# A change to a kernel

A Trainium2 kernel in Tile. Each change is traced through the code before it is run; then its result is given, and at the end why.

## The inputs

From the reference program:

~~~python
D_MODEL = 1024
BATCH = 1
SEQ = 512
DEPTH = 1
GRID_W = 64
CTX_LEN = 256
NA_HEAD_DIM = 64
N_NA_HEADS = (D_MODEL // 2) // NA_HEAD_DIM
NA_WIDTH = N_NA_HEADS * NA_HEAD_DIM
NA_WIN_H = 8
NA_WIN_W = 16
NA_QBLOCK_W = 16
NA_KSPAN_W = NA_QBLOCK_W + NA_WIN_W
ROPE_BASE = 10000.0
HG_DK = 128
HG_DV = 128
N_HG_HEADS = (D_MODEL // 2) // HG_DV
HG_KEY_WIDTH = N_HG_HEADS * HG_DK
HG_WIDTH = N_HG_HEADS * HG_DV
HG_CHUNK = 32
MIX_WIDTH = NA_WIDTH + HG_WIDTH
IN_COLS = 3 * NA_WIDTH + 3 * HG_KEY_WIDTH + 2 * HG_WIDTH
N_EXPERTS = 16
EC_CAPACITY_FACTOR = 2
D_EXPERT = ((8 * D_MODEL // 3 + 63) // 64) * 64
RMS_EPS = 1e-6
kernel_name = 'hybrid_na_hgrn2_ec_diffusion_block'
_drawn_inputs = setup_inputs
def setup_inputs(seed: int = 0) -> dict:
    key = jax.random.key(seed)
    ks = jax.random.split(key, 19)
    nrm = jax.random.normal
    d = D_MODEL
    f32 = jnp.float32
    return {
        'x': nrm(ks[0], (BATCH, SEQ, d), f32),
        'c': nrm(ks[1], (BATCH, d), f32),
        'ctx': nrm(ks[2], (BATCH, CTX_LEN, d), f32),
        'c_ctx': nrm(ks[3], (d,), f32),
        'w_mod': 0.5 * d ** -0.5 * nrm(ks[4], (DEPTH, d, 6 * d), f32),
        'b_mod': 0.01 * nrm(ks[5], (DEPTH, 6 * d), f32),
        'g_pre1': 1.0 + 0.05 * nrm(ks[6], (DEPTH, d), f32),
        'g_post1': 1.0 + 0.05 * nrm(ks[7], (DEPTH, d), f32),
        'g_pre2': 1.0 + 0.05 * nrm(ks[8], (DEPTH, d), f32),
        'g_post2': 1.0 + 0.05 * nrm(ks[9], (DEPTH, d), f32),
        'w_in': d ** -0.5 * nrm(ks[10], (DEPTH, d, IN_COLS), f32),
        'w_out': MIX_WIDTH ** -0.5 * nrm(ks[11], (DEPTH, MIX_WIDTH, d), f32),
        'na_rpb': 0.1 * nrm(ks[12], (DEPTH, N_NA_HEADS, 2 * NA_WIN_H - 1, 2 * NA_WIN_W - 1), f32),
        'hg_lb_logits': 0.5 * nrm(ks[13], (DEPTH + 1, HG_KEY_WIDTH), f32),
        'hg_norm': 1.0 + 0.05 * nrm(ks[14], (DEPTH, HG_DV), f32),
        'w_router': d ** -0.5 * nrm(ks[15], (DEPTH, d, N_EXPERTS), f32),
        'w_gate': d ** -0.5 * nrm(ks[16], (DEPTH, N_EXPERTS, d, D_EXPERT), f32),
        'w_up': d ** -0.5 * nrm(ks[17], (DEPTH, N_EXPERTS, d, D_EXPERT), f32),
        'w_down': D_EXPERT ** -0.5 * nrm(ks[18], (DEPTH, N_EXPERTS, D_EXPERT, d), f32),
    }
def setup_inputs(seed=0):
    import zlib
    import numpy as np
    out = dict(_drawn_inputs(seed))
    spreads = {}
    factors = {'g_post2': 3.807, 'na_rpb': 3.149}
    for name, (base, spread) in spreads.items():
        noise = np.random.default_rng([zlib.crc32(name.encode()), seed]).standard_normal(out[name].shape)
        drawn = base * np.exp(spread * noise) if base else spread * noise
        out[name] = jnp.asarray(drawn.astype(out[name].dtype))
    for name, factor in factors.items():
        out[name] = (out[name] * factor).astype(out[name].dtype)
    return out
~~~

## The kernel

This version passes the check below. Parts that the changes do not touch are left out, as marked.

~~~python
from contextlib import ExitStack
import numpy as np
import concourse.bass as bass
import concourse.tile as tile
from concourse import mybir
from concourse._compat import with_exitstack
F32 = mybir.dt.float32
F32R = mybir.dt.float32r
BF16 = mybir.dt.bfloat16
U32 = mybir.dt.uint32
I32 = mybir.dt.int32
AF = mybir.ActivationFunctionType
OP = mybir.AluOpType
PSUM = bass.MemoryType.PSUM
D = 1024
KT = D // 128
SEQ = 512
CTX = 256
NT = SEQ + CTX
GW = 64
NCB = 4
HG = 4
CH = 32
NE = 16
CAP = 64
DE = 2752
EPS = 1e-6
BIG = 1e30
COLS = {"qn": 0, "kn": 512, "vn": 1024, "qh": 1536, "zf": 2048, "zb": 2560, "ih": 3072, "gh": 3584}
C_ID = 0
C_IOTA = 128
C_WIN = C_IOTA + 64
C_RC = C_WIN + 96
# ... lines 34 to 40 left out
def constants():
# ... lines 42 to 47 left out
    pos = np.where((dd < 32)[:, None], (t // GW)[None, :], (t % GW)[None, :]).astype(np.float32)
# ... lines 49 to 53 left out
    for v, (j, c0) in enumerate(((0, 0), (1, 8), (3, 32))):
# ... lines 55 to 61 left out
    same = s // CH == k // CH
# ... lines 63 to 78 left out
    return np.stack(m, axis=1).astype(np.float32)
# ... lines 80 to 83 left out
def moe_block(ctx: ExitStack, tc: tile.TileContext, I, out, dbg=None):
    nc = tc.nc
    dbg = dbg or {}
    V, S, G, T = nc.vector, nc.scalar, nc.gpsimd, nc.tensor
    def pool(name, bufs=1, side=None, space=None):
        kw = {"reuse_waits": "tile"}
# ... lines 90 to 100 left out
    def big(shape, name, dt=F32):
        return heap.tile(list(shape), dt, name=name, tag="h8", bufs=NSLOT)
    ps = ctx.enter_context(tc.tile_pool(name="ps", bufs=1, space=PSUM))
    def pst(shape, tag, bufs):
        return ps.tile(list(shape), F32, name=tag, tag=tag, bufs=bufs)
    def mmt(shape=(128, 512)):
        return pst(shape, "mm", 2)
    def aux(shape=(128, 512)):
        return pst(shape, "aux", 4)
    def otl(shape=(128, 512)):
        return pst(shape, "o", 2)
    side, side2 = [], []
    def tick(n=1, of=side):
        for _ in range(n):
            while of:
                try:
                    next(of[0])
                    break
                except StopIteration:
                    of.pop(0)
    def slot(n=3):
# ... lines 122 to 128 left out
    cst_cm, cst = pool("cst", side="left")
    cc = cst.tile([128, C_RC], F32, name="cc")
# ... lines 131 to 133 left out
    ident = cc[:, C_ID:C_ID + 128]
    pm05 = cst.tile([128, 8], F32, name="pm05")
# ... lines 136 to 152 left out
    def rnorm_of(ss0, ss1, rs):
        V.tensor_scalar(rs, ss0, ss1, D * EPS, op0=OP.add, op1=OP.add)
        G.tensor_tensor(rs, rs, pm05[:, 0:1], op=OP.pow)
    def rstd_of(ss, rs, n, of=D):
# ... lines 157 to 160 left out
    def load_x(i):
# ... lines 162 to 164 left out
        src = I["x"][i * 128:(i + 1) * 128, :] if i < 4 else I["ctx"][(i - 4) * 128:(i - 3) * 128, :]
# ... lines 166 to 176 left out
    def load(u):
        if u < len(ulist):
            name, half = ulist[u]
            c0 = COLS[name] + 256 * half
# ... lines 181 to 202 left out
    junk = ep.tile([128, D], F32, name="junk")
    def mean_x(i):
        S.activation(junk, xt[i], AF.Square, accum_out=ss[:, i:i + 1])
# ... lines 206 to 225 left out
    xT = ep.tile([128, KT, NT], F32, name="xT")
# ... lines 227 to 233 left out
    def turned(i, g, on_s):
        dst = xT[:, 4 * g:4 * g + 4, i * 128:(i + 1) * 128]
# ... lines 236 to 299 left out
        for n, (wx, hx) in enumerate(((0, 0), (1, 0), (0, 1))):
# ... lines 301 to 382 left out
    modd = dram([2, 4, 512], F32, name="modd")
# ... lines 384 to 408 left out
    mixh = big((128, HG, 4, 128), "mixh")
# ... lines 410 to 414 left out
    for half in range(2):
# ... lines 416 to 418 left out
    at = []
# ... lines 420 to 432 left out
    def hgrn_head(h, fks, q, v):
        X = {}
# ... lines 435 to 507 left out
        for d in range(2):
# ... lines 509 to 511 left out
            for t2 in range(2):
                pX = aux((128, 2, 192))
# ... lines 514 to 522 left out
        for d in range(2):
            x = X[d]
            pT = aux((128, 3, 128))
# ... lines 526 to 528 left out
            for t in range(2):
                T.transpose(pT2[:, t], x["kd"][:, 512 + 128 * t:640 + 128 * t], ident)
            x["kT"] = kT = gp.tile([128, 5, 128], F32, name="kT", bufs=1)
            S.activation(kT[:, 0:3], pT, AF.Copy)
            S.activation(kT[:, 3:5], pT2, AF.Copy)
            yield
            pS = aux((128, 4, 128))
            T.matmul(pS[:, 3], kT[:, 3], v[:, 4], start=True, stop=False)
            T.matmul(pS[:, 3], kT[:, 4], v[:, 5], start=False, stop=True)
            for n, t in enumerate(order[d][:3]):
# ... lines 539 to 541 left out
            for n in range(3):
                a, b = order[d][n], order[d][n + 1]
                V.scalar_tensor_tensor(st[:, b], st[:, a], x["dt"][:, a:a + 1], pS[:, n], op0=OP.mult, op1=OP.add)
            yield
        both = t2k("both", (128, 4, 128))
        V.tensor_add(both, at[0], at[1])
        po = otl((128, 4, 128))
        for t in range(4):
            T.matmul(po[:, t], both[:, t], v[:, t], start=(t == 0), stop=False, skip_group_check=True)
            for d in range(2):
                x = X[d]
                T.matmul(po[:, t], x["qt"][:, t * 128:(t + 1) * 128], x["st"][:, t], start=False, stop=(d == 1),
                         skip_group_check=True)
        yield
# ... lines 556 to 558 left out
        for t in range(4):
            S.activation(y[:, t], po[:, t], AF.Square, accum_out=so[:, t:t + 1])
        rstd_of(so, ro, 4, 128)
        for t in range(4):
            V.scalar_tensor_tensor(y[:, t], po[:, t], ro[:, t:t + 1], gate[:, t, h], op0=OP.mult, op1=OP.mult)
        if "hg" in dbg:
            nc.sync.dma_start(dbg["hg"][:, h * 128:(h + 1) * 128].rearrange("(t p) c -> p t c", p=128), y)
        yield
        pY = aux((128, 512))
        for t in range(4):
            T.transpose(pY[:, t * 128:(t + 1) * 128], y[:, t], ident)
        dst, src = block_order(mixh[:, h], pY)
        V.tensor_copy(dst, src)
        yield
    def hgrn_pair(pr, fk, qs, vs):
        S.preload_act_table_set("natural_log_exp_and_others")
        for f in range(2):
            yield from hgrn_head(2 * pr + f, [fk[0][f], fk[1][f]], qs[f], vs[:, :, f * 128:(f + 1) * 128])
    for pr in range(2):
# ... lines 578 to 580 left out
        for f in range(2):
            q = gp.tile([128, 4, 128], F32, name="q", bufs=4)
            p = feat(w, f, 0, 512)
            S.activation(q, p.rearrange("p (t c) -> p t c", t=4), AF.Copy)
            qs.append(q)
# ... lines 586 to 589 left out
        for t2 in range(3):
            p = mmt((128, 2, 256))
# ... lines 592 to 596 left out
        for d in range(2):
            w = begin(u)
            u += 1
            for f in range(2):
                k_ = gp.tile([128, NT], F32, name="fk", bufs=4)
                for t0, t1 in ((0, 512), (512, 768)):
                    p = feat(w, f, t0, t1)
                    S.activation(k_[:, t0:t1], p, AF.Sigmoid)
                    if t0:
                        tick(1)
# ... lines 607 to 609 left out
                V.tensor_scalar(k_, k_, omlb[:, h:h + 1], lb[:, h:h + 1], op0=OP.mult, op1=OP.add)
                fk[d].append(k_)
        side.append(hgrn_pair(pr, fk, qs, vs))
# ... lines 613 to 616 left out
    def rope(src, tile2):
        t1 = tile2("rp1")
        t2 = tile2("rp2")
        V.stream_shuffle(t2, src, mask=swap)
        V.tensor_mul(t1, src, rc)
        G.tensor_mul(t2, t2, rsn)
        return t1, t2
    krot = big((128, 4, 512), "krot")
    kvc = big((128, 2, 4, 256), "kvc")
    kctx = kvc[:, 0]
    vc = kvc[:, 1].rearrange("p a b -> p (a b)").rearrange("p (t f) -> p t f", t=2)
    for half in range(2):
        w = begin(u)
        u += 1
        for f in range(2):
            hp = 2 * half + f
            p = feat(w, f, 0, 512)
            t1, t2 = rope(p, t2k)
            G.tensor_add(krot[:, hp], t1, t2)
            slot()
            p = feat(w, f, 512, 768)
            S.activation(kctx[:, hp], p, AF.Copy)
            tick(1)
    vd = dram([8, 8, 8, 512], F32, name="vd")
    vnat = big((128, 4, 512), "vnat")
    for half in range(2):
        w = begin(u)
        u += 1
        for t2 in range(3):
            p = mmt((128, 2, 256))
            for i in range(2):
                toks(w, (2 * t2 + i) * 128, p[:, i])
            c = slice(256 * half, 256 * half + 256)
            if t2 < 2:
                V.tensor_copy(vnat[:, 2 * t2:2 * t2 + 2, c], p)
            else:
                S.activation(vc[:, :, c], p, AF.Copy)
            slot()
    for t in range(4):
        for i in range(2):
            nc.sync.dma_start(vd[:, 2 * t + i], vnat[64 * i:64 * i + 64, t])
    vnat = None
    drain()
    gate = None
    close(g_cm)
    k_cm, keep = pool("keep", side="right")
    bef = keep.tile([128, 7, 128], BF16, name="bef")
    nc.gpsimd.dma_start(bef, I["bef"])
    before = [bef[:, 3 - j:7 - j].rearrange("p b c -> p (b c)") for j in range(4)]
    n_cm, np_ = pool("na", side="right")
    ve = big((128, 4, 512), "ve")
    vo = big((128, 3, 512), "vo")
    vblk = vd.rearrange("b r c f -> (b r c) f")
    nc.sync.dma_start(ve, vblk.rearrange("(m p) f -> p m f", p=128))
    nc.sync.dma_start(vo, vblk[64:448].rearrange("(m p) f -> p m f", p=128))
    def wout(k2):
        raw = big((128, 2, D), "woraw")
        nc.sync.dma_start(raw, I["w_out"][k2])
        hi = big((128, 2, D), "wohi", F32R)
        lo = big((128, 2, D), "wolo", F32R)
        for i in range(8):
            k, c = i // 4, slice(256 * (i % 4), 256 * (i % 4) + 256)
            S.activation(hi[:, k, c], raw[:, k, c], AF.Copy)
            V.tensor_sub(lo[:, k, c], raw[:, k, c], hi[:, k, c].bitcast(F32))
# ... lines 681 to 694 stand in the diff
        for f in range(2):
            hp = 2 * half + f
            p = feat(w, f, 0, 512)
            qs_ = n2k("qsc")
            S.activation(qs_, p, AF.Copy, scale=-0.125)
            t1, t2 = rope(qs_, n2k)
            a1, a2, a3 = (a.rearrange("p (r j q) -> p r j q", r=8, j=4) for a in (t1, t2, qs_))
            for j in range(4):
                dst = qb[j // 2][:, hp, 0, j % 2].rearrange("p (r q) -> p r q", q=16)
                G.tensor_add(dst, a1[:, :, j], a2[:, :, j])
# ... lines 705 to 887 stand in the diff
        for i, j in enumerate(rows):
            a = affs[:, j, e:e + 1]
            q = 256 * (i % 2) if n == 128 else 0
            junk = full[:, q:q + n]
            V.tensor_scalar(junk, row[:, c0:c1], a, 0.0, op0=OP.is_gt, op1=OP.add,
                            accum_out=rk[:, j, part:part + 1])
            junk = full[:, q + 128:q + 256] if n == 128 else junk
            V.scalar_tensor_tensor(junk, row[:, c0:c1], a, before[j][:, c0:c1], op0=OP.is_equal, op1=OP.mult,
                                   accum_out=rk[:, j, part + 1:part + 2])
    def spread(e, row, j0, j1):
        for j in range(j0, j1):
            T.transpose(row[:, j * 128:(j + 1) * 128], affs[:, j, e:e + 1].to_broadcast([128, 128]), ident)
    first = {}
    def ranks_first(part):
        if part == 0:
            first["row"] = otl()
            first["rk"] = keep.tile([128, 4, 4], F32, name="rk4")
            spread(0, first["row"], 0, 3)
# ... lines 906 to 947 stand in the diff
    def one_hot(hot, rk, i, j0=0, j1=4):
        n = j1 - j0
        rt = mp.tile([128, 4], F32, name="rt", bufs=2)
# ... lines 951 to 985 stand in the diff
                row, rk = first["row"], first["rk"]
                spread(e, row, 3, 4)
                ranks(e, row, rk, [3], 0, 384, 0)
# ... lines 989 to 994 stand in the diff
                rk = mp.tile([128, 4, 2], F32, name="rk", bufs=2)
                spread(e, row, 0, 4)
                ranks(e, row, rk, range(4), 0, 512, 0)
                one_hot(hot, rk, i)
            yield
            if e0 == 0:
                for _ in range(2 * i):
                    yield
                gather_one(i)
                yield
        if e0:
            yield from gather()
        pg = aux((128, 2))
        for j in range(4):
            T.matmul(pg, hot[:, j], affs[:, j, e0:e0 + 2], start=(j == 0), stop=(j == 3))
        V.tensor_copy(gt, pg)
        pT = aux()
        for j in range(4):
            T.transpose(pT[:, j * 128:(j + 1) * 128], hot[:, j].rearrange("p i c -> p (i c)"), ident)
        S.activation(back, pT, AF.Copy)
# ... lines 1015 to 1021 stand in the diff
            yield
            pg = aux((128, 1))
            for j in range(4):
                T.matmul(pg, hot2[:, j], affs[:, j, NE - 1:NE], start=(j == 0), stop=(j == 3))
            V.tensor_copy(gt2, pg)
            pT = aux()
            for j in range(4):
                T.transpose(pT[:, j * 128:(j + 1) * 128], hot2[:, j].rearrange("p i c -> p (i c)"), ident)
            S.activation(back2, pT, AF.Copy)
    cuts = [(c, min(512, DE - c)) for c in range(0, DE, 512)]
    def expert(e, xT, y, i):
        xe = [xT[:, k, i] for k in range(KT)]
        hid = mp.tile([128, 22, CAP], F32, name="hidT", bufs=1)
        def turn(c, n, sl):
            f0 = c // 128
            pT = aux((128, 4, CAP))
            nf = n // 128
            for f in range(nf):
                T.transpose(pT[:, f], sl[:, f * 128:f * 128 + 128], ident[0:64, 0:64])
            V.tensor_copy(hid[:, f0:f0 + nf], pT[:, 0:nf])
        late = None
        for ci, (c, n) in enumerate(cuts):
            ws = [], []
            for k4, m_ in ((0, 0), (0, 1), (1, 0), (1, 1)):
                nm, t = ("w_gate", "w_up")[m_], ws[m_]
                if n < 256:
                    if k4 == 0:
                        w = big((128, KT, n), nm) if e else keep.tile([128, KT, n], F32, name="wk", bufs=2)
                        nc.sync.dma_start(w, I["w_gu2"][e, m_])
                        t += [w[:, 0:4], w[:, 4:8]]
                else:
                    if c == 0 and nm == "w_gate" and e != 1:
                        w = keep.tile([128, 4, 512], F32, name="wk", bufs=2)
                    elif (c, nm, k4) in ((1536, "w_up", 0), (1536, "w_up", 1), (2048, "w_gate", 0)):
                        w = mp.tile([128, 4, 512], F32, name="wx", bufs=3)
                    else:
                        w = big((128, 4, 512), nm)
                    nc.sync.dma_start(w, I["w_gu"][e, ci, m_, k4])
                    t.append(w)
            p = mmt()
            for k in range(KT):
                for g in range(2):
                    T.matmul(p[64 * g:64 * g + 64, 0:n], xe[k], ws[g][k // 4][:, k % 4, 0:n],
                             start=(k == 0), stop=(k == KT - 1))
            if late:
                turn(*late)
            sl = mp.tile([64, 512], F32, name="sl", bufs=1)
# ... lines 1069 to 1073 left out
            tick(3 if e == NE - 1 else 1)
        if e == NE - 1:
            yield from down_last(hid, late, turn)
            return
        pd = otl()
        for f0 in range(0, 22, 2):
            w = big((128, 2, D), "w_down")
            if f0 < 20:
                nc.sync.dma_start(w, I["w_dn"][e, f0 // 2])
            else:
                w = w.rearrange("p k c -> p (k c)")[:, 0:1536]
                nc.sync.dma_start(w, I["w_dn2"][e])
            for f in range(2):
                for g in range(2):
                    if f0 + f == 21:
                        r, ww = slice(64 * g, 64 * g + 64), w[:, 1024:1536]
                    else:
                        r, ww = slice(0, 128), (w[:, f] if f0 < 20 else w)[:, g * 512:(g + 1) * 512]
# ... lines 1092 to 1095 left out
            if f0 % 4 == 2:
                tick()
        yield
        for g in range(2):
            S.activation(y[i * CAP:(i + 1) * CAP, g * 512:(g + 1) * 512], pd[64 * g:64 * g + 64], AF.Copy)
    pieces = [(0, 512), (512, 256), (768, 256)]
    def down_last(hid, late, turn):
        for q, (c0, nc_) in enumerate(pieces):
            pd = otl()
            step = 2048 // nc_
            for f0 in range(0, 20, step):
                f1 = min(f0 + step, 20)
                m, end = (f1 - f0) * nc_, f1 == 20 and nc_ < 512
                w = big((128, 2048), "w_down")
                nc.sync.dma_start(w[:, 0:m + end * nc_ * 3 // 2], I[f"w_dl{q}"][:, f0 * nc_:f1 * nc_ + end * nc_ * 3 // 2])
                ends_ = w[:, m:]
                if f1 == 20 and not end:
                    ends_ = big((128, 2048), "w_down")
                    nc.sync.dma_start(ends_[:, 0:nc_ * 3 // 2], I[f"w_dl{q}"][:, 20 * nc_:20 * nc_ + nc_ * 3 // 2])
                for f in range(f0, f1 if f1 < 20 else 22):
                    g = f % 2
                    if f == 21:
                        for g in range(2):
                            r, h = slice(64 * g, 64 * g + 64), nc_ // 2
# ... lines 1120 to 1123 left out
                if q == 0 and f0 == 4:
                    turn(*late)
                    drain()
                    side.append(preload())
                tick(1 + (q > 0))
            yield pd[:, 0:nc_]
    def parts(dst, src, gate_):
        S.activation(dst[0], src, AF.Copy, scale=gate_)
        V.scalar_tensor_tensor(dst[1], src, gate_, dst[0].bitcast(F32), op0=OP.mult, op1=OP.subtract)
    def add_rows(j, n, back, yn):
        p = mmt()
        for i in range(2):
            T.matmul(p, back[:, j * 128:(j + 1) * 128], yn[i], start=(i == 0), stop=(i == 1))
        return acc[j][:, n * 512:(n + 1) * 512], p
    def scatter(e0, back, gt, y, r=slice(0, 2 * CAP)):
        if not acc:
            acc2 = [big((128, 2, D), f"acc{i}") for i in range(2)]
            acc.extend(acc2[j // 2][:, j % 2] for j in range(4))
        yy = big((128, 2, 2, 512), "yy", F32R)
        for n in range(2):
            for i in range(2):
                q = slice(i * CAP, (i + 1) * CAP)
                if q.stop <= r.stop:
                    parts([yy[q, 0, n], yy[q, 1, n]], y[q, n * 512:(n + 1) * 512], gt[q, i:i + 1])
        yield
        for j in range(4):
            for n in range(2):
                a, p = add_rows(j, n, back[r], [yy[r, 0, n], yy[r, 1, n]])
                if e0 == 0:
                    V.tensor_copy(a, p)
                else:
                    V.tensor_add(a, a, p)
            yield
    sel = []
    s0 = select(0, sel)
    for _ in range(2):
        next(s0)
# ... lines 1161 to 1167 stand in the diff
        if e0 + 2 < NE:
            side.append(select(e0 + 2, sel))
            for _ in expert(e0 + 1, xT, y, 1):
                pass
            drain()
            side.append(scatter(e0, back, gt, y))
    side.append(scatter(NE - 2, back, gt, y, slice(0, CAP)))
    xT2, back2, gt2 = sel.pop(0)
    g2 = big((128, 2, D), "g2")[:, 0]
    gain(g2, 3)
    sums = mp.tile([128, 4, 4], F32, name="sums")
    o = big((128, 2, D), "o0"), big((128, 2, D), "o1")
    o = [o[j // 2][:, j % 2] for j in range(4)]
    yl = big((128, 2, D), "yl", F32R)
    ends = []
    def preload():
        for j in range(4):
            ends.append(aux((128, 256)))
            T.matmul(ends[j], ident, acc[j][:, 768:1024], start=True, stop=False)
            yield
    def totals(q, c):
        for j in range(4):
            p = mmt((128, c.stop - c.start))
            for i in range(2):
                T.matmul(p, back2[:, j * 128:(j + 1) * 128], yl[:, i, c], start=(i == 0), stop=(i == 1))
            a = acc[j][:, c]
            V.tensor_add(a, a, p)
            S.activation(o[j][:, c], a, AF.Square, accum_out=sums[:, j, q:q + 1])
            G.tensor_mul(a, a, g2[:, c])
            if q:
                V.tensor_scalar(sums[:, j, 3:4], sums[:, j, 0:1], sums[:, j, 1:2], D * EPS, op0=OP.add, op1=OP.add)
            yield
    for q, pd in enumerate(expert(NE - 1, xT, None, 1)):
        if q:
            drain()
        c = slice(pieces[q][0], sum(pieces[q]))
        parts([yl[:, 0, c], yl[:, 1, c]], pd, gt2)
        if q < 2:
            side.append(totals(q, c))
# ... lines 1207 to 1209 left out
    rsl = mp.tile([128, 4], F32, name="rsl")
    for j in range(4):
        S.activation(o[j][:, c], ends[j], AF.Square, accum_out=sums[:, j, 2:3])
        if j % 2:
            r = rsl[:, j - 1:j + 1]
            V.tensor_add(r, sums[:, j - 1:j + 1, 2], sums[:, j - 1:j + 1, 3])
            G.tensor_tensor(r, r, pm05[:, 0:2], op=OP.pow)
    a, b, c = slice(0, 512), slice(512, 768), slice(768, 1024)
    for j in range(4):
        r = rsl[:, j:j + 1]
        rows = slice(j * 128, (j + 1) * 128)
        S.activation(o[j][:, b], acc[j][:, b], AF.Copy, scale=r)
        G.tensor_add(o[j][:, b], o[j][:, b], res[j][:, b])
        V.scalar_tensor_tensor(o[j][:, c], ends[j], r, g2[:, c], op0=OP.mult, op1=OP.mult)
        V.scalar_tensor_tensor(o[j][:, a], acc[j][:, a], r, res[j][:, a], op0=OP.mult, op1=OP.add)
        (V if j > 1 else G).tensor_add(o[j][:, c], o[j][:, c], res[j][:, c])
# ... lines 1226 to 1231 left out
def layout(x, c, ctx, c_ctx, w_mod, b_mod, g_pre1, g_post1, g_pre2, g_post2, w_in, w_out, na_rpb,
           hg_lb_logits, hg_norm, w_router, w_gate, w_up, w_down):
# ... lines 1234 to 1246 left out
    rpb = rp[:, start[:, None] + np.arange(272)[None, :]].transpose(1, 0, 2)
# ... lines 1248 to 1250 left out
    gu = np.stack([w_gate, w_up], axis=1)
    w_gu = tiles(gu[..., :2560].reshape(NE, 2, 2, 4, 128, 5, 512), 0, 5, 1, 2, 4, 3, 6)
    w_gu2 = tiles(gu[..., 2560:].reshape(NE, 2, 8, 128, 192), 0, 1, 3, 2, 4)
    w_dn = tiles(w_down[:, :2560].reshape(NE, 10, 2, 128, D), 0, 1, 3, 2, 4)
    last = w_down[:, 2688:].reshape(NE, 64, 2, 512).transpose(0, 2, 1, 3).reshape(NE, 128, 512)
    w_dn2 = np.concatenate([w_down[:, 2560:2688], last], axis=2)
    wl = w_down[NE - 1]
    w_dl = {}
    for q, (c0, n) in enumerate(((0, 512), (512, 256), (768, 256))):
        wq = wl[:, c0:c0 + n]
        w_dl[f"w_dl{q}"] = np.concatenate([
            wq[:2560].reshape(20, 128, n).transpose(1, 0, 2).reshape(128, 20 * n), wq[2560:2688],
            wq[2688:].reshape(64, 2, n // 2).transpose(1, 0, 2).reshape(128, n // 2)], axis=1)
    return {
        "w_gu": w_gu, "w_gu2": w_gu2, "w_dn": w_dn[:NE - 1], "w_dn2": w_dn2[:NE - 1], **w_dl,
        "w_mod1": tiles(w_mod[:, :2048].reshape(4, 2, 128, 2, 2, 512), 4, 0, 2, 1, 3, 5),
        "w_mod2": tiles(w_mod[:, 2048:].reshape(8, 128, 2, 2048), 2, 0, 1, 3),
        "x": x[0], "xb": x[0][token_order()], "ctx": ctx[0], "small": small, "rows": rows, "rpb": rpb,
        "hg_norm": np.asarray(hg_norm),
        "w_in": tiles(np.asarray(w_in)[0].reshape(8, 128, 16, 256), 2, 1, 0, 3),
        "w_out": tiles(np.asarray(w_out)[0].reshape(4, 2, 128, D), 0, 2, 1, 3),
        "w_router": np.asarray(w_router)[0], "consts": constants(), "bef": earlier(),
    }
def kernel(**inputs):
# ... lines 1275 to 1282 left out
    out = nc.dram_tensor("out_0_dram", (SEQ, D), F32, kind="ExternalOutput").ap()
# ... lines 1284 to 1289 left out
    return full.reshape(1, SEQ, D)
~~~

## The check

Each version is built for the chip and then run in the instruction-level simulator with its race detector on. The run must end, and the outputs must be finite and agree with the reference within bounds. A version can fail by a data race, a semaphore race, a deadlock, NaN or inf, wrong values, a read of memory that it has not written, or a refusal by the build. The simulator fills memory that was never written with NaN and refuses most reads of bytes that still belong to an earlier tile. Tile gives a tile its slot at its first write; tiles of one tag take their slots in the order in which the code first writes them, while other ready work may be reordered; a deadlock over slots is found when the kernel is built.

## Change 1, to the kernel above

~~~diff
--- before.py
+++ after.py
@@ -681,14 +681,87 @@
         return hi, lo
     def outproj(p, lhs, w, n):
         m = 0
-        for wx, lx in ((0, 0), (1, 0), (0, 1)):
-            for k in range(4):
-                T.matmul(p, lhs[lx][:, k], w[k // 2][wx][:, k % 2, n * 512:(n + 1) * 512],
-                         start=(m == 0), stop=(m == 11))
-                m += 1
+        for k2 in range(2):
+            for wx, lx in ((0, 0), (1, 0), (0, 1)):
+                for k in range(2):
+                    T.matmul(p, lhs[lx][:, 2 * k2 + k], w[k2][wx][:, k, n * 512:(n + 1) * 512],
+                             start=(m == 0), stop=(m == 11))
+                    m += 1
     qb = [big((128, 4, 2, 2, 128), f"qb{i}") for i in range(2)]
     def n2k(name):
-        return np_.tile([128, 512], F32, name=name, tag="s", bufs=5)
+        return np_.tile([128, 512], F32, name=name, tag="s", bufs=6)
+    rpb = np_.tile([128, 8, 272], F32, name="rpb")
+    nc.sync.dma_start(rpb, I["rpb"])
+    wr = np_.tile([128, KT, NE], F32, name="wr")
+    nc.sync.dma_start(wr, I["w_router"].rearrange("(k p) e -> p k e", p=128))
+    biases = [np_.tile([128, 512], F32, name=f"bias{i}") for i in range(2)]
+    for b in biases:
+        G.memset(b[:, 256:512], 0.0)
+    vt = [[ve[:, 0], ve[:, 1]], [vo[:, 0], vo[:, 1]], [vo[:, 1], vo[:, 2]], [ve[:, 2], ve[:, 3]]]
+    pos = {}
+    def att_a(j, hp):
+        c0 = (0, 8, 24, 32)[j]
+        off = (16, 8, 8, 0)[j]
+        var = (0, 1, 1, 2)[j]
+        win = cc[:, C_WIN + 32 * var:C_WIN + 32 * var + 32]
+        pa = [slice(64 * g, 64 * g + 64) for g in range(2)]
+        for g in range(2):
+            G.tensor_sub(biases[g][:, 0:256].rearrange("p (b r c) -> p r b c", b=4, r=8),
+                         win[:, None, :].to_broadcast([128, 8, 32]).rearrange("p r (b c) -> p r b c", c=8),
+                         rpb[:, 2 * hp + g, off:off + 256].rearrange("p (r b c) -> p r b c", r=8, b=4))
+        p = [aux(), aux()]
+        kw = krot[:, hp].rearrange("p (r b c) -> p b r c", r=8, b=8)[:, c0 // 8:c0 // 8 + 4]
+        for g in range(2):
+            T.matmul(p[g][:, 0:256], qb[j // 2][pa[g], hp, 0, j % 2], kw[pa[g]], start=True, stop=True)
+        for g in range(2):
+            T.matmul(p[g][:, 256:512], qb[j // 2][pa[g], hp, 1, j % 2], kctx[pa[g], hp], start=True, stop=True)
+        r = []
+        for g in range(2):
+            s = n2k("s")
+            mn = np_.tile([128, 4], F32, name="mn", bufs=8)
+            V.tensor_tensor_reduce(out=s, in0=p[g], in1=biases[g], op0=OP.add, op1=OP.min, scale=1.0, scalar=3e38,
+                                   accum_out=mn[:, 1:2])
+            S.activation(s, s, AF.Exp, scale=-1.0, bias=mn[:, 1:2], accum_out=mn[:, 2:3])
+            r.append((s, mn))
+        return r
+    def att_n(s, mn):
+        V.reciprocal(mn[:, 3:4], mn[:, 2:3])
+        V.tensor_scalar(s, s, mn[:, 3:4], None, op0=OP.mult)
+    def att_b(s):
+        pT = aux((128, 4, 128))
+        for i in range(4):
+            T.transpose(pT[:, i], s[:, i * 128:(i + 1) * 128], ident)
+        sT = np_.tile([128, 4, 128], F32, name="sT", bufs=4)
+        S.activation(sT, pT, AF.Copy)
+        return sT
+    def att_c(j, hp, sT):
+        if hp == 0:
+            pos[j] = otl((128, 4, 128))
+        for i in range(4):
+            vv = vt[j][i] if i < 2 else vc[:, i - 2]
+            for g in range(2):
+                T.matmul(pos[j][64 * g:64 * g + 64, hp], vv[:, hp * 128 + g * 64:hp * 128 + g * 64 + 64], sT[g][:, i],
+                         start=(i == 0), stop=(i == 3))
+    def attention():
+        units = [(j, hp) for j in range(4) for hp in range(4)]
+        A, B = {}, {}
+        for n in range(len(units) + 3):
+            if n < len(units):
+                A[n] = att_a(*units[n])
+            if 0 <= n - 1 < len(units):
+                for a in A[n - 1]:
+                    att_n(*a)
+            if 0 <= n - 2 < len(units):
+                B[n - 2] = [att_b(a[0]) for a in A.pop(n - 2)]
+            if n >= 3:
+                j, hp = units[n - 3]
+                att_c(j, hp, B.pop(n - 3))
+                done(j, hp)
+            yield
+    mhi = big((128, HG, 4, 128), "mhi", F32R)
+    mlo = big((128, HG, 4, 128), "mlo", F32R)
+    wo = []
+    att = attention()
     for half in range(2):
         w = begin(u)
         u += 1
@@ -705,183 +778,168 @@
             for i in range(2):
                 dst = qb[i][:, hp, 1].rearrange("p j (r q) -> p r j q", q=16)
                 S.activation(dst, a3[:, :, 2 * i:2 * i + 2], AF.Copy)
+            if half:
+                next(att)
+            else:
+                for h in (2 * f, 2 * f + 1):
+                    S.activation(mhi[:, h], mixh[:, h], AF.Copy)
+                    V.tensor_sub(mlo[:, h], mixh[:, h], mhi[:, h].bitcast(F32))
+        if half == 0:
+            mixh = None
+            wo.append(wout(2))
     tab = rc = rsn = None
-    rpb = np_.tile([128, 8, 272], F32, name="rpb")
-    nc.sync.dma_start(rpb, I["rpb"])
-    wr = np_.tile([128, KT, NE], F32, name="wr")
-    nc.sync.dma_start(wr, I["w_router"].rearrange("(k p) e -> p k e", p=128))
-    mhi = big((128, HG, 4, 128), "mhi", F32R)
-    mlo = big((128, HG, 4, 128), "mlo", F32R)
-    for h in range(HG):
-        S.activation(mhi[:, h], mixh[:, h], AF.Copy)
-        V.tensor_sub(mlo[:, h], mixh[:, h], mhi[:, h].bitcast(F32))
-    mixh = None
+    wo.append(wout(3))
     res2 = [big((128, 2, D), f"res{i}") for i in range(2)]
     res = [res2[j // 2][:, j % 2] for j in range(4)]
-    def out_state(mhi, mlo):
-        wo = [wout(2), wout(3)]
+    def out_state(mhi, mlo, wo):
         for j in range(4):
             for n in range(2):
                 p = mmt()
                 outproj(p, (mhi[:, :, j], mlo[:, :, j]), wo, n)
                 S.activation(res[j][:, n * 512:(n + 1) * 512], p, AF.Copy)
                 yield
-    side.append(out_state(mhi, mlo))
-    mhi = mlo = None
-    affs = cst.tile([128, 4, NE], F32, name="affs")
-    vt = [[ve[:, 0], ve[:, 1]], [vo[:, 0], vo[:, 1]], [vo[:, 1], vo[:, 2]], [ve[:, 2], ve[:, 3]]]
-    pos = {}
-    biases = [np_.tile([128, 512], F32, name=f"bias{i}") for i in range(2)]
-    for b in biases:
-        G.memset(b[:, 256:512], 0.0)
-    def att_a(j, h):
-        c0 = (0, 8, 24, 32)[j]
-        off = (16, 8, 8, 0)[j]
-        var = (0, 1, 1, 2)[j]
-        win = cc[:, C_WIN + 32 * var:C_WIN + 32 * var + 32]
-        hp, pa = h // 2, slice(64 * (h % 2), 64 * (h % 2) + 64)
-        bias = biases[h % 2]
-        G.tensor_sub(bias[:, 0:256].rearrange("p (b r c) -> p r b c", b=4, r=8),
-                     win[:, None, :].to_broadcast([128, 8, 32]).rearrange("p r (b c) -> p r b c", c=8),
-                     rpb[:, h, off:off + 256].rearrange("p (r b c) -> p r b c", r=8, b=4))
-        p = aux()
-        kw = krot[pa, hp].rearrange("p (r b c) -> p b r c", r=8, b=8)[:, c0 // 8:c0 // 8 + 4]
-        T.matmul(p[:, 0:256], qb[j // 2][pa, hp, 0, j % 2], kw, start=True, stop=True)
-        T.matmul(p[:, 256:512], qb[j // 2][pa, hp, 1, j % 2], kctx[pa, hp], start=True, stop=True)
-        s = n2k("s")
-        mn = np_.tile([128, 4], F32, name="mn", bufs=4)
-        V.tensor_tensor_reduce(out=s, in0=p, in1=bias, op0=OP.add, op1=OP.min, scale=1.0, scalar=3e38,
-                               accum_out=mn[:, 1:2])
-        S.activation(s, s, AF.Exp, scale=-1.0, bias=mn[:, 1:2], accum_out=mn[:, 2:3])
-        return s, mn
-    def att_n(s, mn):
-        V.reciprocal(mn[:, 3:4], mn[:, 2:3])
-        V.tensor_scalar(s, s, mn[:, 3:4], None, op0=OP.mult)
-    def att_b(s):
-        pT = aux((128, 4, 128))
-        for i in range(4):
-            T.transpose(pT[:, i], s[:, i * 128:(i + 1) * 128], ident)
-        sT = np_.tile([128, 4, 128], F32, name="sT", bufs=3)
-        S.activation(sT, pT, AF.Copy)
-        return sT
-    def att_c(j, hp, sT):
-        if hp == 0:
-            pos[j] = otl((128, 4, 128))
-        for i in range(4):
-            vv = vt[j][i] if i < 2 else vc[:, i - 2]
-            for g in range(2):
-                T.matmul(pos[j][64 * g:64 * g + 64, hp], vv[:, hp * 128 + g * 64:hp * 128 + g * 64 + 64], sT[g][:, i],
-                         start=(i == 0), stop=(i == 3))
+    side.append(out_state(mhi, mlo, wo))
+    mhi = mlo = wo = None
+    affs = keep.tile([128, 4, NE], F32, name="affs")
+    rsx = keep.tile([128, 4], F32, name="rsx")
     wo_na = []
-    gs = [big((128, 2, D), f"gs{i}") for i in range(2)]
-    g1, sh2, s2 = gs[0][:, 0], gs[0][:, 1], gs[1][:, 0]
+    gx = big((128, 2, D), "gx")
+    g1, xr1 = gx[:, 0], gx[:, 1]
+    def modrow(v):
+        return modd.rearrange("b (v h) c -> (b v) (h c)", v=2)[v:v + 1]
     def gain(t, v):
-        src = modd.rearrange("b (v h) c -> (b v) (h c)", v=2)[v:v + 1]
-        nc.sync.dma_start(t, src.to_broadcast([128, D]))
-    for t, v in ((g1, 0), (sh2, 1), (s2, 2)):
-        gain(t, v)
-    cr = cst.tile([128, NE], F32, name="cr")
-    shT = np_.tile([128, KT, 128], F32, name="hT2", bufs=1)
+        nc.sync.dma_start(t, modrow(v).to_broadcast([128, D]))
+    gain(g1, 0)
+    ssT = keep.tile([128, 2, KT], F32, name="ssT")
+    sh2T, s2T = ssT[:, 0], ssT[:, 1]
+    for i in range(2):
+        nc.sync.dma_start(ssT[:, i], modrow(1 + i)[0].rearrange("(k p) -> p k", p=128))
+    cr = keep.tile([128, NE], F32, name="cr")
     def shift_logits():
-        for k4 in range(2):
-            pT = aux((128, 4, 128))
-            for i in range(4):
-                T.transpose(pT[:, i], sh2[:, (4 * k4 + i) * 128:(4 * k4 + i + 1) * 128], ident)
-            V.tensor_copy(shT[:, 4 * k4:4 * k4 + 4], pT)
-        yield
         pr_ = aux((128, NE))
         for k in range(KT):
-            T.matmul(pr_, shT[:, k], wr[:, k], start=(k == 0), stop=(k == KT - 1))
+            T.matmul(pr_, sh2T[:, k:k + 1].to_broadcast([128, 128]), wr[:, k], start=(k == 0), stop=(k == KT - 1))
         V.tensor_copy(cr, pr_)
+        V.tensor_tensor(wr, wr, s2T[:, :, None].to_broadcast([128, KT, NE]), op=OP.mult)
         yield
-    h22 = [big((128, 2, D), f"h2{i}") for i in range(2)]
-    h2 = [h22[j // 2][:, j % 2] for j in range(4)]
+    x3 = big((128, 2, D), "x3")
+    xr3, junk3 = x3[:, 0], x3[:, 1]
     early = {}
     def project(j, hp):
         if hp == 0:
-            if not wo_na:
-                wo_na.extend([wout(0), wout(1)])
             early[j] = ([np_.tile([128, 4, 128], F32R, name=nm, bufs=1) for nm in ("nhi", "nlo")], [mmt(), mmt()])
         (nhi, nlo), p = early[j]
         S.activation(nhi[:, hp], pos[j][:, hp], AF.Copy)
         V.tensor_sub(nlo[:, hp], pos[j][:, hp], nhi[:, hp].bitcast(F32))
         for n in range(2):
+            c = slice(n * 512, (n + 1) * 512)
+            if hp == 0:
+                T.matmul(p[n], ident, res[j][:, c], start=True, stop=False)
             for m, (wx, a) in enumerate(((0, nhi), (1, nhi), (0, nlo))):
-                T.matmul(p[n], a[:, hp], wo_na[hp // 2][wx][:, hp % 2, n * 512:(n + 1) * 512],
-                         start=(hp == 0 and m == 0), stop=(hp == 3 and m == 2))
-    def finish(j):
-        if j not in early:
-            nhi = np_.tile([128, 4, 128], F32R, name="nhi", bufs=1)
-            nlo = np_.tile([128, 4, 128], F32R, name="nlo", bufs=1)
-            S.activation(nhi, pos[j], AF.Copy)
-            V.tensor_sub(nlo, pos[j], nhi.bitcast(F32))
-        src = I["xb"][j * 128:(j + 1) * 128, :]
-        if j < 3:
-            nc.gpsimd.dma_start(gs[1][:, 1], src)
-            xr = [gs[1][:, 1, n * 512:(n + 1) * 512] for n in range(2)]
-        else:
-            xr = [n2k("xr") for _ in range(2)]
-            for n in range(2):
-                nc.gpsimd.dma_start(xr[n], src[:, n * 512:(n + 1) * 512])
-        if not wo_na:
-            wo_na.extend([wout(0), wout(1)])
-        yield
-        mg = m = res[j]
-        sj = np_.tile([128, 8], F32, name="sj", bufs=2)
-        junk = np_.tile([128, 512], F32, name="junk2", bufs=1)
-        for n in range(2):
-            c = slice(n * 512, (n + 1) * 512)
-            if j in early:
-                p = early[j][1][n]
-            else:
-                p = mmt()
-                outproj(p, (nhi, nlo), wo_na, n)
-            V.tensor_add(m[:, c], p, res[j][:, c])
-            S.activation(junk, m[:, c], AF.Square, accum_out=sj[:, n:n + 1])
-            yield
-        for n in range(2):
-            c = slice(n * 512, (n + 1) * 512)
-            V.tensor_mul(mg[:, c], m[:, c], g1[:, c])
-        rnorm_of(sj[:, 0:1], sj[:, 1:2], sj[:, 2:3])
-        yield
-        x1 = res[j]
-        xs2 = h2[j]
-        for n in range(2):
-            c = slice(n * 512, (n + 1) * 512)
-            V.scalar_tensor_tensor(x1[:, c], mg[:, c], sj[:, 2:3], xr[n], op0=OP.mult, op1=OP.add)
-            S.activation(junk, x1[:, c], AF.Square, accum_out=sj[:, 3 + n:4 + n])
-            V.tensor_mul(xs2[:, c], x1[:, c], s2[:, c])
-            if n:
-                rnorm_of(sj[:, 3:4], sj[:, 4:5], sj[:, 5:6])
-            yield
-        if "x1" in dbg:
-            nc.gpsimd.dma_start(dbg["x1"][j * 128:(j + 1) * 128], x1)
+                T.matmul(p[n], a[:, hp], wo_na[hp // 2][wx][:, hp % 2, c], start=False, stop=(hp == 3 and m == 2))
+    def router(x, evac=S):
         hT2 = np_.tile([128, KT, 128], F32, name="hT2", bufs=1)
         for k4 in range(2):
             pT = aux((128, 4, 128))
             for i in range(4):
-                T.transpose(pT[:, i], xs2[:, (4 * k4 + i) * 128:(4 * k4 + i + 1) * 128], ident)
+                T.transpose(pT[:, i], x[:, (4 * k4 + i) * 128:(4 * k4 + i + 1) * 128], ident)
             S.activation(hT2[:, 4 * k4:4 * k4 + 4], pT, AF.Copy)
             yield
         pr_ = aux((128, NE))
         for k in range(KT):
             T.matmul(pr_, hT2[:, k], wr[:, k], start=(k == 0), stop=(k == KT - 1))
-        if j == 3:
+        yield pr_
+    def soft(j, sm, between=None):
+        a = affs[:, j]
+        V.tensor_reduce(sm[:, 1:2], a, axis=mybir.AxisListType.X, op=OP.max, negate=True)
+        S.activation(a, a, AF.Exp, bias=sm[:, 1:2], accum_out=sm[:, 2:3])
+        if between:
+            between()
+        V.reciprocal(sm[:, 3:4], sm[:, 2:3])
+        V.tensor_scalar(a, a, sm[:, 3:4], None, op0=OP.mult)
+    halves = [slice(n * 512, (n + 1) * 512) for n in range(2)]
+    def finish(j):
+        nhi = np_.tile([128, 4, 128], F32R, name="nhi", bufs=1)
+        nlo = np_.tile([128, 4, 128], F32R, name="nlo", bufs=1)
+        S.activation(nhi, pos[j], AF.Copy)
+        V.tensor_sub(nlo, pos[j], nhi.bitcast(F32))
+        nc.gpsimd.dma_start(xr1, I["xb"][j * 128:(j + 1) * 128, :])
+        if not wo_na:
+            wo_na.extend([wout(0), wout(1)])
+        yield
+        x1 = res[j]
+        sj = np_.tile([128, 8], F32, name="sj", bufs=2)
+        junk = junk3[:, 0:512]
+        for n, c in enumerate(halves):
+            p = mmt()
+            outproj(p, (nhi, nlo), wo_na, n)
+            V.tensor_add(x1[:, c], p, x1[:, c])
+            S.activation(junk, x1[:, c], AF.Square, accum_out=sj[:, n:n + 1])
             yield
-        for n in range(2):
-            c = slice(n * 512, (n + 1) * 512)
-            S.activation(xs2[:, c], xs2[:, c], AF.Copy, scale=sj[:, 5:6])
-            G.tensor_add(xs2[:, c], xs2[:, c], sh2[:, c])
-        sm = np_.tile([128, 4], F32, name="sm", bufs=2)
-        V.scalar_tensor_tensor(affs[:, j], pr_, sj[:, 5:6], cr, op0=OP.mult, op1=OP.add)
-        V.tensor_reduce(sm[:, 1:2], affs[:, j], axis=mybir.AxisListType.X, op=OP.max, negate=True)
-        S.activation(affs[:, j], affs[:, j], AF.Exp, bias=sm[:, 1:2], accum_out=sm[:, 2:3])
-        V.reciprocal(sm[:, 3:4], sm[:, 2:3])
-        V.tensor_scalar(affs[:, j], affs[:, j], sm[:, 3:4], None, op0=OP.mult)
+        for c in halves:
+            V.tensor_mul(x1[:, c], x1[:, c], g1[:, c])
+        rnorm_of(sj[:, 0:1], sj[:, 1:2], sj[:, 2:3])
         yield
-        if "h2" in dbg:
-            nc.gpsimd.dma_start(dbg["h2"][j * 128:(j + 1) * 128], xs2)
-    side.insert(0, shift_logits())
+        for n, c in enumerate(halves):
+            V.scalar_tensor_tensor(x1[:, c], x1[:, c], sj[:, 2:3], xr1[:, c], op0=OP.mult, op1=OP.add)
+            S.activation(junk, x1[:, c], AF.Square, accum_out=sj[:, 3 + n:4 + n])
+            if n:
+                rnorm_of(sj[:, 3:4], sj[:, 4:5], rsx[:, j:j + 1])
+            yield
+        for pr_ in router(x1):
+            if pr_ is None:
+                yield
+        V.scalar_tensor_tensor(affs[:, j], pr_, rsx[:, j:j + 1], cr, op0=OP.mult, op1=OP.add)
+        soft(j, np_.tile([128, 4], F32, name="sm", bufs=2))
+        yield
+    s3 = np_.tile([128, 16], F32, name="s3")
+    ax3 = np_.tile([128, NE], F32, name="ax3")
+    def before_last():
+        nc.gpsimd.dma_start(xr3, I["xb"][384:512, :])
+        yield
+        for n, c in enumerate(halves):
+            S.activation(junk3[:, 0:512], xr3[:, c], AF.Square, accum_out=s3[:, 14 + n:15 + n])
+        V.tensor_scalar(s3[:, 13:14], s3[:, 14:15], s3[:, 15:16], D * EPS, op0=OP.add, op1=OP.add)
+        for pr_ in router(xr3):
+            if pr_ is None:
+                yield
+        V.tensor_copy(ax3, pr_)
+        yield
+    def finish_last():
+        p = early[3][1]
+        x1 = res[3]
+        junk, junkv = (junk3[:, c] for c in halves)
+        q = lambda n: s3[:, n:n + 1]
+        for n, c in enumerate(halves):
+            S.activation(junk, p[n], AF.Square, accum_out=q(n))
+            V.tensor_mul(x1[:, c], p[n], g1[:, c])
+        products = router(x1)
+        next(products)
+        next(products)
+        c = halves[0]
+        V.scalar_tensor_tensor(junkv, x1[:, c], 2.0, xr3[:, c], op0=OP.mult, op1=OP.mult, accum_out=q(3))
+        S.activation(junk, x1[:, c], AF.Square, accum_out=q(5))
+        rnorm_of(q(0), q(1), q(2))
+        c = halves[1]
+        V.scalar_tensor_tensor(junkv, x1[:, c], 2.0, xr3[:, c], op0=OP.mult, op1=OP.mult, accum_out=q(4))
+        V.scalar_tensor_tensor(junkv, x1[:, c], 1.0, x1[:, c], op0=OP.mult, op1=OP.mult, accum_out=q(6))
+        pr_ = next(products)
+        V.tensor_scalar(q(7), q(5), q(6), q(2), op0=OP.add, op1=OP.mult)
+        V.tensor_scalar(q(7), q(7), q(3), q(4), op0=OP.add, op1=OP.add)
+        V.tensor_scalar(q(7), q(7), q(2), q(13), op0=OP.mult, op1=OP.add)
+        G.tensor_tensor(q(7), q(7), pm05[:, 0:1], op=OP.pow)
+        a = affs[:, 3]
+        V.scalar_tensor_tensor(a, pr_, q(2), ax3, op0=OP.mult, op1=OP.add)
+        def rows_of(n):
+            c = halves[n]
+            V.scalar_tensor_tensor(x1[:, c], x1[:, c], q(2), xr3[:, c], op0=OP.mult, op1=OP.add)
+        rows_of(0)
+        V.scalar_tensor_tensor(a, a, q(7), cr, op0=OP.mult, op1=OP.add)
+        soft(3, np_.tile([128, 4], F32, name="sm", bufs=2), lambda: rows_of(1))
+        for n, c in enumerate(halves):
+            S.activation(junk, x1[:, c], AF.Square, accum_out=q(8 + n))
+    def last_factor():
+        rnorm_of(s3[:, 8:9], s3[:, 9:10], rsx[:, 3:4])
     def ranks(e, row, rk, rows, c0, c1, part):
         n = c1 - c0
         full = keep.tile([128, 512], BF16, name="cmp", bufs=1)
@@ -906,42 +964,26 @@
         else:
             ranks(0, first["row"], first["rk"], range(3), 0, 384, 0)
         yield
-    units = [(j, h) for j in range(4) for h in range(8)]
-    A, B = {}, {}
-    LB, LC = 4, 5
-    for n in range(len(units) + LC):
-        if n < len(units):
-            A[n] = att_a(*units[n])
-        if 0 <= n - 2 < len(units):
-            att_n(*A[n - 2])
-        if 0 <= n - LB < len(units):
-            B[n - LB] = att_b(A.pop(n - LB)[0])
-        if n - LC >= 0 and (n - LC) % 2:
-            j, h = units[n - LC]
-            hp = h // 2
-            att_c(j, hp, [B.pop(n - LC - 1), B.pop(n - LC)])
-            if j in [3] and hp > 1:
-                for i in range(0 if hp == 2 else hp, hp + 1):
-                    project(j, i)
-            if hp == 3 and j < 3:
-                side.append(finish(j))
-                if j == 2:
-                    side += [ranks_first(0), ranks_first(1)]
-        tick()
+    def done(j, hp):
+        if j == 3 and hp > 1:
+            for i in range(0 if hp == 2 else hp, hp + 1):
+                project(j, i)
+        if hp == 3 and j < 3:
+            side.append(finish(j))
+            if j == 1:
+                side.append(before_last())
+            if j == 2:
+                side.extend([ranks_first(0), ranks_first(1)])
+    side.append(shift_logits())
+    for _ in att:
+        tick(2)
     ctx.enter_context(tc.manual_schedule())
-    end = finish(3)
-    for c in "eeteeteetteee":
-        if c == "e":
-            next(end, None)
-        else:
-            tick()
     drain()
-    for _ in end:
-        pass
+    finish_last()
     if "aff" in dbg:
         nc.gpsimd.dma_start(dbg["aff"].rearrange("(t p) e -> p t e", p=128), affs)
     close(n_cm)
-    g1 = sh2 = s2 = gs = None
+    gx = g1 = xr1 = x3 = xr3 = junk3 = None
     m_cm, mp = pool("moe", side="right")
     acc = []
     iota = cc[:, C_IOTA:C_IOTA + CAP]
@@ -951,35 +993,39 @@
         V.tensor_reduce(rt[:, 0:n], rk[:, j0:j1], axis=mybir.AxisListType.X, op=OP.add)
         V.tensor_tensor(hot[:, j0:j1, i], iota[:, None, :].to_broadcast([128, n, CAP]),
                         rt[:, 0:n, None].to_broadcast([128, n, CAP]), op=OP.is_equal)
+        V.tensor_tensor(hot[:, 4 + j0:4 + j1, i], hot[:, j0:j1, i],
+                        rsx[:, j0:j1, None].to_broadcast([128, n, CAP]), op=OP.mult)
     def select(e0, out):
-        room = big((128, 1536), "room") if e0 else mp.tile([128, 1536], F32, name="room")
-        hot = room[:, 0:512].rearrange("p (j i c) -> p j i c", j=4, i=2)
-        xT = room[:, 512:1536].rearrange("p (k i c) -> p k i c", k=KT, i=2)
+        room = big((128, 2048), "room")
+        hot = room[:, 0:1024].rearrange("p (j i c) -> p j i c", j=8, i=2)
+        xT = room[:, 1024:2048].rearrange("p (k i c) -> p k i c", k=KT, i=2)
         back = mp.tile([128, 512], F32R, name="back", tag="back", bufs=2)
         gt = mp.tile([128, 2], F32, name="gt", bufs=2)
         out.append((xT, back, gt))
+        def normed(k, dst, src, on_s=True):
+            if on_s:
+                S.activation(dst, src, AF.Identity, scale=s2T[:, k:k + 1], bias=sh2T[:, k:k + 1])
+            else:
+                V.tensor_scalar(dst, src, s2T[:, k:k + 1], sh2T[:, k:k + 1], op0=OP.mult, op1=OP.add)
         def gather():
             for k4 in range(2):
                 pX = aux((128, 4, 2, CAP))
                 for k in range(4):
                     for j in range(4):
-                        T.matmul(pX[:, k], h2[j][:, (4 * k4 + k) * 128:(4 * k4 + k + 1) * 128], hot[:, j],
+                        T.matmul(pX[:, k], res[j][:, (4 * k4 + k) * 128:(4 * k4 + k + 1) * 128], hot[:, 4 + j],
                                  start=(j == 0), stop=(j == 3))
-                S.activation(xT[:, 4 * k4:4 * k4 + 4], pX, AF.Copy)
+                for k in range(4):
+                    normed(4 * k4 + k, xT[:, 4 * k4 + k], pX[:, k])
                 yield
         def gather_one(i):
-            pG = aux()
-            for j in range(4):
-                for g in range(2):
-                    T.matmul(pG[64 * g:64 * g + 64], hot[:, j, i], h2[j][:, g * 512:(g + 1) * 512],
-                             start=(j == 0), stop=(j == 3))
-            xg = mp.tile([128, 512], F32, name="xg", tag="back", bufs=2)
-            S.activation(xg, pG, AF.Copy)
-            pX = aux((128, 4, 2, CAP))
-            for k in range(4):
-                T.transpose(pX[:, k].rearrange("p g c -> p (g c)"), xg[:, k * 128:(k + 1) * 128], ident)
-            V.tensor_copy(xT[:, 0:4, i], pX[:, :, 0])
-            S.activation(xT[:, 4:8, i], pX[:, :, 1], AF.Copy)
+            for k2 in range(4):
+                pX = aux((128, 2, CAP))
+                for k in range(2):
+                    for j in range(4):
+                        T.matmul(pX[:, k], res[j][:, (2 * k2 + k) * 128:(2 * k2 + k + 1) * 128], hot[:, 4 + j, i],
+                                 start=(j == 0), stop=(j == 3))
+                for k in range(2):
+                    normed(2 * k2 + k, xT[:, 2 * k2 + k, i], pX[:, k], k == 0)
         for i in range(2):
             e = e0 + i
             if e == 0:
@@ -989,6 +1035,7 @@
                 ranks(e, row, rk, range(3), 384, 512, 2)
                 one_hot(hot, rk, i, 0, 3)
                 ranks(e, row, rk, [3], 384, 512, 2)
+                last_factor()
                 one_hot(hot, rk, i, 3, 4)
             else:
                 row = aux()
@@ -1015,7 +1062,7 @@
         if e0 + 2 == NE:
             hot2 = big((128, 4, 2, CAP), "hot2")
             for i in range(2):
-                G.tensor_copy(hot2[:, :, i], hot[:, :, 1])
+                G.tensor_copy(hot2[:, :, i], hot[:, 0:4, 1])
             back2 = big((128, 512), "back2", F32R)
             gt2 = mp.tile([128, 1], F32, name="gt2")
             out.append((xT, back2, gt2))
@@ -1161,7 +1208,7 @@
     side.append(s0)
     for e0 in range(0, NE, 2):
         xT, back, gt = sel.pop(0)
-        y = big((128, D), "y")
+        y = mp.tile([128, D], F32, name="y", bufs=1)
         for _ in expert(e0, xT, y, 0):
             pass
         drain()
~~~

### Trace

1. Hunks in order.
- `outproj`: matmul order regrouped by `k2`; start at m=0, stop at m=11.
- `n2k`: tag "s" goes from 5 to 6 slots.
- `rpb`, `wr`, `biases`, `vt` move up. Attention becomes a generator working on head pairs: `aux` 2+2 per unit, `sT` 4 slots, `mn` 8.
- The query loop calls `next(att)` for half 1 and splits `mixh` for half 0.
- `out_state` takes `wo`; `affs`, `rsx`, `cr`, `ssT` go in `keep`.
- `gs`/`h22` become `gx`, `x3`; `shift_logits`, `project`, `finish` are rewritten; `router`, `soft`, `before_last`, `finish_last`, `last_factor` are new.
- The drive loop becomes `for _ in att: tick(2)`; `done` appends side work.
- `one_hot` also writes a scaled `hot`; `room` is 2048 wide; the gather reads `res`; `y` moves to `mp`.

2. `outproj`. m runs 0..11: k2=0 gives m=0..5 and k2=1 gives 6..11. The operands `lhs[lx][:, 2*k2+k]` and `w[k2][wx][:, k]` are the same 12 pairs as before. Closed by `stop=(m == 11)`.

3. Early attention. Does `att_a` read queries that are not yet written? At half 1, f=0 the first `next(att)` runs n=0, unit (0,0), which reads `qb[0][..., 0, ...]` for hp=0, written in half 0. f=1 runs n=1, unit (0,1), hp=1, also from half 0. The next iteration, n=2 with hp=2, comes after the loop. `krot`, `kctx`, `rpb` and `biases` are written above. `done` is defined before n=3 needs it. No unwritten read.

4. Tag "s". At iteration n, `att_a` makes two tiles while units n-1 and n-2 are still live: 6 tiles, 6 slots. Unit n-3 had its last read in `att_b` at iteration n-1. `sT`: `B[n-2]` is written while `B[n-3]` is live, 4 of 4. Both fit.

5. Operands. `sh2T[:, k:k+1].to_broadcast([128,128])` is an SBUF stationary operand like the one in `spread`. `V.scalar_tensor_tensor(a, pr_, q(2), ax3, ...)` has one PSUM tensor, because `ax3` was copied to SBUF; the Trainium skill allows a VectorE instruction one PSUM tensor input. GpSimd's `pow` works only on `s3` and `rsx` in SBUF. The `ssT` load walks 4-byte runs, slow but within the descriptor count (1024 elements).

6. `mm` slots: `mmt` has 2. Users in the attention phase are `out_state` (one per yield), `finish(j)` (two, one per half) and `project(3, 0)`, which takes both through `[mmt(), mmt()]`. When are those two freed? Their last readers are in `finish_last`: `S.activation(junk, p[n], AF.Square, ...)` and `V.tensor_mul(x1[:, c], p[n], g1[:, c])`. That runs after `drain()`. The question is whether all `finish(2)` matmuls are written before `project(3, 0)`.

7. Count of yields. `tick` advances `of[0]` and, on StopIteration, pops and tries the next one in the same tick, so one tick equals one yield.
- `out_state`: 4×2 = 8.
- `shift_logits`: 1.
- `finish(j)`: 1 after the weight loads, 2 in the outproj loop, 1 after `rnorm_of`, 2 in the next loop, 2 for the router's None results (the third result is `pr_` and does not yield), 1 at the end: 9.
- `before_last`: 1 after the DMA, 2 router, 1 after `ax3`: 4.

8. Count of ticks. `side` is empty after the earlier `drain()`, and the printed query loop does not tick. Attention has 16+3 = 19 iterations; n=0 and 1 are consumed early, so the drive loop sees n=2..18, with two ticks after each. `done(j, hp)` comes at n = 4j+hp+3: `finish(0)` is appended at n=6, `finish(1)` and `before_last` at n=10, `finish(2)` and the two `ranks_first` at n=14, and the projection at (3,2) is at n=17.
- n=2..5, ticks 1-8: `out_state`.
- tick 9 (n=6): `shift_logits`; ticks 10-18: `finish(0)`, ending at n=10.
- ticks 19-27: `finish(1)`, n=11 to the first tick of n=15.
- ticks 28-31: `before_last`, from the second tick of n=15 to the first tick of n=17.
- tick 32 (second of n=17): first yield of `finish(2)`.
- ticks 33 and 34 (n=18): the two `outproj` calls of `finish(2)`.
The queue is never empty in between, so nothing shifts the count.

9. Order at n=17. `done(3, 2)` runs inside the generator before the ticks of n=17, hence after tick 30. It executes `project(3, 0)`, which writes both `mm` tiles with `T.matmul(p[n], ident, res[j][:, c], start=True, stop=False)`. Only at ticks 33 and 34 does `finish(2)` ask for `p = mmt()`. Its first write therefore follows the two early tiles in tag order and needs one of their slots released.

10. Can a reorder release the slot? `early[3]`'s first tile is freed only after `S.activation(junk, p[n], ...)` in `finish_last`. There `junk` is `junk3[:, 0:512]`. `finish(2)` writes the same bytes: `junk = junk3[:, 0:512]` followed by `S.activation(junk, x1[:, c], AF.Square, ...)`, and that instruction needs `x1` from `V.tensor_add(x1[:, c], p, x1[:, c])`, which reads the `mm` tile that is waiting. The later write to `junk` depends on the earlier write. So the `finish(2)` matmul waits for the slot, the slot waits for `finish_last`'s square, and that square waits for `finish(2)`'s square, which waits for the matmul. Apart from the slot wait, which the tag order fixes, the cycle is made of data edges, so no reordering breaks it; `ctx.enter_context(tc.manual_schedule())`, which holds from before `finish_last`, does not help either.

11. Comparison with the removed loop, to check the constant. It ran one tick for each of 37 iterations. `finish(2)` was appended at n=28; `finish(1)` ran n=21..29, and `finish(2)` gave its yields from n=30, with its two `outproj` calls at n=31 and 32. `project(3, 0)` was at n=34. The slots were taken in the right order there by two iterations. The added `before_last`, 4 yields ahead of `finish(2)`, and the new tick budget take that margin away: before n=17 there are 30 ticks, while 33 are needed for the first outproj and 34 for both.

12. `nhi`/`nlo`, one slot each, are also shared: `finish(2)` asks for them at tick 32, between `project(3, 2)` and `project(3, 3)`. Its write waits for the projection at n=18, which does not depend on it, so reordering could resolve this one. It is not a second certain cycle.

13. Remaining places. `hot` holds 8×2×64 = 1024 columns and `xT` 1024, so `room` of 2048 fits. `last_factor` writes `rsx[:, 3:4]` before `one_hot(hot, rk, i, 3, 4)` reads it, and the first `one_hot` reads only columns 0..2. `hot2` copies `hot[:, 0:4, 1]`, the unscaled part. The `heap` totals cannot be formed, since `NSLOT` is left out.

14. Weighing. The values traced look consistent and no illegal operand was found. The `mm` cycle is certain on every schedule and is met when the slots are assigned in the build, before any simulation. Unseen heap room is a possible earlier stop. The forecast is a deadlock over the two `mm` slots between `finish(2)` and `early[3]`.

Verdict before the run: it deadlocks (chance of passing: 4 in 100).

### Result

The version deadlocked.

~~~text
DeadlockException: Deadlock detected!
Tile mm_4274 (needed by I-4275, InstMatmult from kernel.py::687) is waiting for a slot of tag 'mm' (without tag= or offset=, a tile's tag is its name) of pool 'ps' (bufs=2); all of that tag's slots are held by mm_4214, mm_4215.
If the tiles on a line above must be live at the same time, raise bufs= for their tag or give some of them another tag.
  line 1331, in kernel: with tile.TileContext(nc) as tc:
~~~

## Trying a fix

Step 10 found it, on the counts of steps 8 and 9: mm_4274 is the `mmt()` tile of `finish(2)` in `outproj`, whose matmul is I-4275; mm_4214 and mm_4215 are the `early[3]` pair. `before_last`, queued at j == 1, delays `finish(2)` by four ticks.

~~~diff
--- before.py
+++ after.py
@@ -971,8 +971,6 @@
         if hp == 3 and j < 3:
             side.append(finish(j))
-            if j == 1:
-                side.append(before_last())
             if j == 2:
-                side.extend([ranks_first(0), ranks_first(1)])
+                side.extend([before_last(), ranks_first(0), ranks_first(1)])
     side.append(shift_logits())
     for _ in att:
~~~

With `before_last` queued behind it, `finish(2)` starts at tick 28 and writes its two projections at ticks 29 and 30, both in n=16, just before `project(3, 0)` in n=17. There is no spare tick. `before_last` still ends in `drain()`, ahead of `finish_last`. The remaining risk is a fault the deadlock hid, above all room in the heap, whose `NSLOT` is not printed. Chance of passing: 72 in 100.

The patched version deadlocked.

~~~text
DeadlockException: Deadlock detected!
  line 1329, in kernel: with tile.TileContext(nc) as tc:
~~~

### A second try, on top of the first

The `mm` fault is gone: the message no longer names `mm_4274` or any other tile. The line it gives, 1329, only opens the kernel's `TileContext`, so what follows is recounted from the code. `s3` is a tile of `np_`, which `close(n_cm)` closes. Pool `moe` then opens on the same side, likely over those bytes. Yet `last_factor`, called inside `select(0, sel)`, reads `s3[:, 8:9]` and `s3[:, 9:10]`. Before it, `one_hot(hot, rk, i, 0, 3)` writes `rt`, an `mp` tile. If a tile such as `rt` waits for `s3`, while `manual_schedule` keeps VectorE's order, `last_factor` stands behind it. `s3` has to outlive `np_`: `keep` supplies that, as for `rsx`, and leaves the late call. No other `np_` tile is used after the close in the printed lines.

~~~diff
--- before.py
+++ after.py
@@ -893,5 +893,5 @@
         soft(j, np_.tile([128, 4], F32, name="sm", bufs=2))
         yield
-    s3 = np_.tile([128, 16], F32, name="s3")
+    s3 = keep.tile([128, 16], F32, name="s3")
     ax3 = np_.tile([128, NE], F32, name="ax3")
     def before_last():
~~~

`keep` stays open through the experts, so no tile of `mp` can wait for `s3`, and `last_factor` reads bytes that nobody else is given. The cost is 64 bytes a partition in `keep`, moved out of `np_`, before padding. The message named no tile, so another wait could be meant. Heap room and the numerics of `finish_last`, with its expanded square sum, have still not run. Chance of passing: 77 in 100.

The patched version passed the check.

The pass confirms that an `s3` that outlives `np_` ends the second deadlock; the patched version was not run on a chip. That `moe` takes over the bytes of `s3` is inferred, since the lines of `pool` are left out, and that `rt` is the waiting tile is not shown. The patch cures both faults but gives up running `before_last` beside attention: its yields now fall in `drain()`. The `mm` order has no spare tick.

## Why change 1 failed

Slots of one tag go out in the order of first writes, as the check's text says, so when all of that tag's slots are held, at least one of them must be freed by uses that do not depend on the tile that waits for a slot. Before the change, both `mm` tiles of `finish(2)` were written ahead of the early projection, with one tick to spare.

A tile used after its pool closes can likewise block whatever takes its bytes. Before the change, `select` read no tile of `np_`; `last_factor` brought that read.

On a chip. The build stops while the instructions are being ordered, so no program exists and nothing reaches a chip.

The trace in hindsight. The forecast was right for the first deadlock, by the right cause. Steps 7 to 10 decided it, and their tick counts recount correctly.

Step 5 is false in "works only on `s3` and `rsx`": the `rnorm_of` in `finish` also raises `sj[:, 2:3]` to the power, which is SBUF too.

Step 13 overlooked that `last_factor` reads `s3`, a tile of `np_`, after `close(n_cm)`. With the tick order mended alone, the build still deadlocked; with `s3` in `keep` as well, the patched version passed. Step 12's one-slot order is gone in the patched version, where `finish(2)` asks for `nhi` and `nlo` at tick 28, before `project(3, 0)`. Step 13 left the `heap` totals open, since `NSLOT` is unseen; the pass shows that there was room.

To carry over. When generators are advanced by a fixed number of ticks per iteration, and one of them gains yields, a new one is queued ahead of another, or the iterations become fewer, recount at which iteration each tile of a shared tag is first written. Compare that with the iteration where a long-lived tile takes the last slots. When work moves to a later phase, check also that every tile it reads comes from a pool that is still open there, or that nothing which must run before the read waits for that tile's bytes.
